# A change to a kernel

A Trainium2 kernel in raw Bass. Each change is traced through the code before it is run; then its result is given, and at the end why.

## The inputs

From the reference program:

~~~python
D_MODEL = 1024
BATCH = 1
SEQ = 256
DEPTH = 2
N_MEM = 256
HEAD_DIM = 64
N_MEM_HEADS = 4
MEM_WIDTH = N_MEM_HEADS * HEAD_DIM
CONV_WIDTH = D_MODEL - MEM_WIDTH
CONV_K = 3
N_Q_HEADS = CONV_WIDTH // HEAD_DIM
N_KV_HEADS = 4
GROUP = N_Q_HEADS // N_KV_HEADS
Q_WIDTH = N_Q_HEADS * HEAD_DIM
KV_WIDTH = N_KV_HEADS * HEAD_DIM
A_PROJ = 3 * CONV_WIDTH + MEM_WIDTH
B_PROJ = Q_WIDTH + MEM_WIDTH
WINDOW = 128
BLOCK = 128
REL_BUCKETS = 32
REL_MAX_DIST = 128
D_FF = ((8 * D_MODEL + 3 * 256 - 1) // (3 * 256)) * 256
N_A = DEPTH // 2
N_B = DEPTH - N_A
EPS = 1e-5
N_MIXERS = 2
N_ML_LAYERS = (DEPTH + 1) // 2
N_NSA_LAYERS = DEPTH // 2
RMS_EPS = 1e-6
LN_EPS = 1e-6
NEG_INF = -1e30
ML_INNER = 2 * D_MODEL
ML_HEADS = 4
ML_DH = ML_INNER // ML_HEADS
ML_CONV = 4
ML_QKV_BLK = 4
ML_NBLK = ML_INNER // ML_QKV_BLK
ML_CHUNK = 64
NSA_HEADS = 16
NSA_GROUPS = 4
NSA_HPG = NSA_HEADS // NSA_GROUPS
NSA_DK = 64
NSA_DV = 64
NSA_INNER = NSA_HEADS * NSA_DV
ROPE_DIM = NSA_DK // 4
def setup_inputs(seed=0):
    out = dict(first_inputs(seed))
    for name, value in second_inputs(seed + 1).items():
        if name != "x":
            out[name + "_2"] = value
    return out
def setup_inputs(seed=0):
    import zlib
    import numpy as np
    out = dict(_drawn_inputs(seed))
    spreads = {}
    factors = {'kv_norm': 3.934,
     'b_sinks': 6.75,
     'mem_norm': 7.967,
     'ml_conv_b_2': 3.077,
     'ml_ln_w_2': 5.395,
     'ml_skip_2': 8.0,
     'nsa_norm_2': 8.0,
     'nsa_b_gate_2': 8.0,
     'nsa_cmp_pe_2': 4.659,
     'final_norm_2': 2.957}
    for name, (base, spread) in spreads.items():
        noise = np.random.default_rng([zlib.crc32(name.encode()), seed]).standard_normal(out[name].shape)
        drawn = base * np.exp(spread * noise) if base else spread * noise
        out[name] = __import__('jax').numpy.asarray(drawn.astype(out[name].dtype))
    for name, factor in factors.items():
        out[name] = (out[name] * factor).astype(out[name].dtype)
    return out
~~~

## The kernel

This version passes the check below. Parts that the changes do not touch are left out, as marked.

~~~python
from contextlib import ExitStack
import numpy as np
import concourse.bass as bass
from concourse import mybir
F32 = mybir.dt.float32
F32R = mybir.dt.float32r
ALU = mybir.AluOpType
ACT = mybir.ActivationFunctionType
AX_X = mybir.AxisListType.X
P = 128
T = 256
D = 1024
KC = D // P
HD = 64
# ... lines 15 to 19 left out
NEG = -1e30
# ... lines 21 to 24 left out
NCMP = 15
# ... lines 26 to 31 left out
for _name, _n in (("mem_norm", 8), ("mix0", 8), ("ffn0", 8), ("kv", 8), ("mix1", 8), ("ffn1", 8), ("final1", 8),
                  ("ml", 8), ("nsa", 8), ("final2", 8), ("aconv", 18), ("mlconv", 64), ("mlconvb", 16), ("lnw", 16),
                  ("skip", 16), ("sinks", 12), ("bif", 1), ("bgate", 48), ("pe", 64), ("cmpmask", 30), ("cmpany", 2)):
# ... lines 35 to 39 left out
        self.u, self.n, self.bank, self.free = u, n, bank, free
# ... lines 41 to 50 left out
        bank = banks[len(out) % len(banks)] if isinstance(banks, list) else banks(e)
# ... lines 52 to 87 left out
def _ml_bank(e):
    kind, c = e
    if kind == "x":
# ... lines 91 to 102 left out
PAIRS = [("mem", 0, c) for c in range(2)] + [("swa", 0, c) for c in range(6)] + [("mem", 1, c) for c in range(2)]
# ... lines 104 to 122 left out
def swa_head(c, h):
    return 6 * (c // 3) + c % 3 + 3 * h
def pair_banks(t):
    return (0, 2) if t < PAIRS_A[1] else (2 * (t % 2), 2 * (t % 2) + 1)
# ... lines 127 to 129 left out
def build(nc, xT, x_d, memT, mem_d, stream, cols_d, ident_d, causal_d, bias_d, swamask_d, rope_d, sel_d, bd_d, mlw_d,
          gsel_d, gatew_d, w1_d, w2_d, rows_d, out):
    with ExitStack() as ctx:
        def sem(name):
            return ctx.enter_context(nc.semaphore(name))
# ... lines 135 to 137 left out
        def region(nbytes):
            at = top[0]
            top[0] += (nbytes + 31) // 32 * 32
            assert top[0] <= room, (top[0], room)
            return at
        def place(name, at, shape, dt=F32):
            return nc.alloc_sbuf_tensor_at(name, shape, dt, offset=base + at)
        def own(name, shape, dt=F32):
            n = int(np.prod(shape[1:])) * 4
            return place(name, region(n), shape, dt)
        raw = own("raw", [P, RAW, 1024])
        wh = own("wh", [P, RING, 1024], F32R)
        wl = own("wl", [P, RING, 1024], F32R)
        x = own("x", [P, 2, D])
        hxa_at = region(16384)
        hxa = place("hxa", hxa_at, [P, KC, 2, T], F32R)
        xsq_at = region(8192)
        xjunk = place("xjunk", xsq_at, [P, D])
        xo = place("xo", hxa_at, [P, D])
        grow2 = place("grow2", xsq_at + 4096, [P, D])
        gw8 = place("gw8", xsq_at + 4096, [P, 2, ML_CH, 32])
        R = own("R", [P, T])
        rm_at = region(T * 4)
        Rm = place("Rm", rm_at, [P, T])
        partner = place("partner", rm_at, [P, T])
        std_at = region(T * 4)
# ... lines 164 to 172 stand in the diff
        warm = eps[:, 3:4]
        gain2 = own("gain2", [P, KC])
        mcol = own("mcol", [P, 8])
        mssq, mstd, mrt = mcol[:, 0:2], mcol[:, 2:4], mcol[:, 4:6]
        ssq = own("ssq", [P, 8, 2])
        std2 = own("std2", [P, 8, 2])
        rt2 = own("rt2", [P, 8, 2])
        rml = own("rml", [P, 2])
        ms = own("ms", [P, 2])
        diag = own("diag", [P, 2, P])
        nmax = own("nmax", [P, 2, 6])
        sums = own("sums", [P, 3, 6])
        coef = own("coef", [P, 3, 6])
        esink = own("esink", [P, 2, 4])
        gates = own("gates", [P, 2, 48])
        gcol = own("gcol", [P, 2, 4])
        vmean = own("vmean", [P, 2])
        gwh = own("gwh", [P, KC, 48], F32R)
        gwl = own("gwl", [P, KC, 48], F32R)
        A = region(16384)
        B = region(16384)
        C = region(17792)
        Dr = region(16384)
        E = region(16384)
        F = region(12 * 384 * 4)
# ... lines 198 to 200 left out
        mem = place("mem", Dr + 8192, [P, KC, T])
# ... lines 202 to 219 left out
        nsinks = place("nsinks", E + 13376, [P, 12])
        biasm = place("biasm", F, [P, 12, 384])
        swamask = place("swamask", Dr + 4096, [P, 384])
# ... lines 223 to 261 left out
        blocks64 = place("blocks64", F, [P, 32 * 4 * NCMP + 4])
        blk = blocks64[:, 0:32 * 4 * NCMP].rearrange("p (v t g c) -> p v t g c", v=2, t=16, g=4)
# ... lines 264 to 274 left out
        h1 = place("h1", E + 11264, [P, 2, 4 * NCMP])
        n_y = place("n_y", E + 11776, [P, T])
        n_e = place("n_e", E + 12800, [P, 2, T])
        kcmp = place("kcmp", E + 14848, [P, 2, NCMP])
        vx = place("vx", E + 8192, [P, 2, 2, 2, HD])
        cs = place("cs", E + 14976, [P, 2, 4, NCMP])
# ... lines 281 to 285 left out
        ps = ctx.enter_context(nc.psum_tensor("ps", [P, 8, 512], F32))
        def col(name, i=0, n=1, rows=slice(0, P)):
            if name == "final1*ml":
                return gain2[:, i:i + 1]
            a = COLS[name][0] + i
            return cols[rows, a:a + n]
        landed = [sem(f"landed{i}") for i in range(RAW)]
        xT_landed = [sem(f"xT_landed{i}") for i in range(2)]
        x_landed, grow1_landed, grow2_landed = sem("x_landed"), sem("grow1_landed"), sem("grow2_landed")
        mem_landed, cols_landed, ident_landed, consts_landed, bias_landed, bd_landed, mlw_landed, w1_landed = (
            sem(n) for n in ("mem_landed", "cols_landed", "ident_landed", "consts_landed", "bias_landed", "bd_landed",
                             "mlw_landed", "w1_landed"))
        wh_ready, wl_ready, unit_done, proj_taken = (
            sem(n) for n in ("wh_ready", "wl_ready", "unit_done", "proj_taken"))
        consts_set, gain2_ready, gw_ready, bias_ready = (
            sem(n) for n in ("consts_set", "gain2_ready", "gw_ready", "bias_ready"))
        x_ready, memx_landed, mssq_ready, mstd_ready, mrt_ready, norms_landed, first_landed, half_hi, half_lo = (
            sem(n) for n in ("x_ready", "memx_landed", "mssq_ready", "mstd_ready", "mrt_ready", "norms_landed",
                             "first_landed", "half_hi", "half_lo"))
        x_turned, ssq_ready, std2_ready, rt2_ready, diag_ready, rrow_made, rrow_ready, x1_ready, out_ready, half_ready, xo_made, last_ready = (
            sem(n) for n in ("x_turned", "ssq_ready", "std2_ready", "rt2_ready", "diag_ready", "rrow_made",
                             "rrow_ready", "x1_ready", "out_ready", "half_ready", "xo_made", "last_ready"))
        xg_ready, ms_ready = sem("xg_ready"), sem("ms_ready")
        hi_ready, lo_ready = sem("hi_ready"), sem("lo_ready")
        swamask_landed = sem("swamask_landed")
        silu_ready, prod_ready, yhi_ready, y_ready, acc_done = (
            sem(n) for n in ("silu_ready", "prod_ready", "yhi_ready", "y_ready", "acc_done"))
        gu_done, h_ready, h_turned = (sem(n) for n in ("gu_done", "h_ready", "h_turned"))
        scores_ready, rowmax_ready, exp_ready, probs_ready, nsinks_ready = (
            sem(n) for n in ("scores_ready", "rowmax_ready", "exp_ready", "probs_ready", "nsinks_ready"))
        turned, pT_copied, pair_out = (sem(n) for n in ("turned", "pT_copied", "pair_out"))
        conv_ready, xconv_ready, qk_ready, qk_copied, v_done, vmean_ready, skip_ready, mbd_ready, gw8_ready, gw8_zeroed = (
            sem(n) for n in ("conv_ready", "xconv_ready", "qk_ready", "qk_copied", "v_done", "vmean_ready",
                             "skip_ready", "mbd_ready", "gw8_ready", "gw8_zeroed"))
        gsel_landed = sem("gsel_landed")
        gq_copied = sem("gq_copied")
        gsum_ready, g_negabs, g_ln, g_ready, g_m, g_em_ready, g_turned, gcol_ready = (
            sem(n) for n in ("gsum_ready", "g_negabs", "g_ln", "g_ready", "g_m", "g_em_ready", "g_turned",
                             "gcol_ready"))
        ml_scored, ml_rows_made, ml_rows_copied, ml_log_decayed, ml_decayed, ml_masked, ml_weighed, v_centred = (
            sem(n) for n in ("ml_scored", "ml_rows_made", "ml_rows_copied", "ml_log_decayed", "ml_decayed",
                             "ml_masked", "ml_weighed", "v_centred"))
        ml_summed, ml_den_ready, ml_squared, ml_parted, ml_part_copied, ml_sq_summed, ml_var_ready, ml_std_ready, ml_normed, ml_done = (
            sem(n) for n in ("ml_summed", "ml_den_ready", "ml_squared", "ml_parted", "ml_part_copied", "ml_sq_summed", "ml_var_ready",
                             "ml_std_ready", "ml_normed", "ml_done"))
        partners_zeroed, k_partners, q_partner, q_cos, q_sin, q_roped = (
            sem(n) for n in ("partners_zeroed", "k_partners", "q_partner", "q_cos", "q_sin", "q_roped"))
        n_scored, n_max, n_cmax, n_exp, n_cexp, n_coef, n_sel, n_win, n_cmp, n_turned, n_copied, n_out, n_zeroed = (
            sem(n) for n in ("n_scored", "n_max", "n_cmax", "n_exp", "n_cexp", "n_coef", "n_sel", "n_win", "n_cmp",
                             "n_turned", "n_copied", "n_out", "n_zeroed"))
        glog_done, glog_copied, glog_turned, glog_ready, gexp_ready = (
# ... lines 337 to 343 stand in the diff
        def z_of(c):
            if c < 2:
                return zpre[:, c, :]
            return zlo[:, c, :] if c < 8 else zhi[:, c - 8, :]
        NEEDS = {}
        for c in range(2):
            NEEDS["mem", 0, c] = PA["K", 0, 1].n + 1
            NEEDS["mem", 1, c] = PB["q", 6 + c].n + 1
        for c in range(6):
            NEEDS["swa", 0, c] = PB["q", c].n + 1
        for c in range(8):
            NEEDS["nsa", c] = PN["q", c].n + 1
        class Chain:
            def __init__(self, eng, s):
                self.eng, self.sem, self.n = eng, s, 0
            def __call__(self, ins):
                ins.then_inc(self.sem, 1)
                self.n += 1
                self.eng.wait_ge(self.sem, self.n)
        block = ctx.enter_context(nc.Block())
        @block.sync
        def _(sp):
# ... lines 366 to 380 left out
            sp.dma_start(mem[:], memT).then_inc(mem_landed, 16)
# ... lines 382 to 415 left out
        def _(pe):
# ... lines 417 to 490 left out
            def rrow(row, bank):
                pe.wait_ge(diag_ready, row + 1)
                for t in range(2):
                    mm = pe.matmul(ps[:, bank, t * P:t * P + P], ones[:], diag[:, t, :], start=True, stop=True)
# ... lines 495 to 535 left out
            def scores(t):
                kind, layer, c = PAIRS[t]
                if t >= 1:
                    pe.wait_ge(exp_ready, t if t < PAIRS_A[1] else t - 1)
                pe.wait_ge(proj_taken, NEEDS[kind, layer, c])
                banks = pair_banks(t)
                for st in range(2):
                    for h in range(2):
                        rows = slice(HD * h, HD * h + HD)
                        if kind == "mem":
# ... lines 546 to 553 left out
            def turn(t):
                kind, layer, c = PAIRS[t]
# ... lines 556 to 558 left out
                for h in range(2):
                    pr = prob[:, t % 2, 512 * h:512 * h + 512]
                    if kind == "mem":
# ... lines 562 to 569 left out
            def values(t):
                kind, layer, c = PAIRS[t]
# ... lines 572 to 574 left out
                if kind == "mem" and layer == 0:
                    pe.wait_ge(proj_taken, PA["V", 0].n + 1)
                for step in range(2):
                    for h in range(2):
                        rows = slice(HD * h, HD * h + HD)
                        pt = pT[:, t % 2, h, :]
                        if kind == "mem":
                            head = slice((2 * c + h) * HD, (2 * c + h) * HD + HD)
                            mm = pe.matmul(ps[rows, 6, 0:T], mv[:, layer, step, head], pt[:, step * T:step * T + T],
# ... lines 584 to 816 left out
            def compress():
                pe.wait_ge(w1_landed, 16)
                pe.wait_ge(blk_ready, 4)
                for t in range(16):
                    for kv in range(2):
                        at = (16 * kv + t) * 4 * NCMP
# ... lines 823 to 825 left out
            def compress_out(kv):
# ... lines 827 to 829 left out
                for g in range(4):
                    h1g = h1[:, kv, g * NCMP:g * NCMP + NCMP]
                    if kv == 0:
                        rows = slice(HD * (g % 2), HD * (g % 2) + HD)
                        mm = pe.matmul(ps[rows, 4, g // 2 * NCMP:g // 2 * NCMP + NCMP], w2[:, 0, :], h1g,
                                       start=True, stop=True)
                    else:
                        for st in range(2):
                            r0 = 2 * HD // 2 * (g % 2) + 32 * st
                            mm = pe.matmul(ps[r0:r0 + NCMP, 4, HD + g // 2 * HD:2 * HD + g // 2 * HD], h1g, w2[:, 1, :],
# ... lines 840 to 873 left out
            def n_scores(p):
# ... lines 875 to 883 left out
                for st in range(2):
# ... lines 885 to 891 left out
                    for h in range(2):
                        rows = slice(HD * h, HD * h + HD)
                        mm = pe.matmul(ps[:, 2 * h, 384 + NCMP * st:384 + NCMP * st + NCMP], nq[rows, p, tok],
# ... lines 895 to 993 left out
        def _(act):
# ... lines 995 to 1012 left out
            def high_pair(src, hx, gain, p):
                for k in (2 * p, 2 * p + 1):
                    act.activation(hx[:, k, 0, :], src[:, k, :], ACT.Copy, scale=col(gain, k)).then_inc(hi_ready, 1)
            def square(q, t, junk=xjunk, src=x):
                act.activation(junk[:], src[:, t, :], ACT.Square, accum_out=ssq[:, q, t:t + 1]).then_inc(ssq_ready, 1)
# ... lines 1018 to 1024 left out
            def root2(q, e):
                act.activation(std2[:, q, :], ssq[:, q, :], ACT.Sqrt, bias=eps[:, e:e + 1], scale=1.0 / D)\
                    .then_inc(std2_ready, 1)
            def highs(hx, gain, stage, turned, banks, before=None):
                for k in range(KC):
# ... lines 1030 to 1035 left out
                    act.activation(hx[:, k, 0, :], ps[:, banks[b], h * T:h * T + T], ACT.Copy,
                                   scale=col(gain, k)).then_inc(hi_ready, 1)
            def attend(a, b, plan, fills, out_plan):
                n = b - a
                done = 0
                for i in range(max(n + 3, len(fills) + 1)):
                    f = fills[i] if i < len(fills) else []
                    cs = [e for e in fills[i - 1] if e[0] == "c"] if 1 <= i <= len(fills) else []
                    if cs:
                        for e in f[:1]:
                            ahead_of(plan[e], e)
                        for e in cs:
# ... lines 1048 to 1050 left out
                    if not cs:
# ... lines 1052 to 1084 left out
                pair_high(a + 6)
                copy_turned(a + 7)
                ahead(PB_OUT["out", 1])
                pair_high(a + 7)
                for k in range(2, KC):
                    ahead(PB_OUT["out", k])
            def exps(t):
                kind, layer, c = PAIRS[t]
                act.wait_ge(rowmax_ready, t + 1)
                if t >= 2:
                    act.wait_ge(turned, t - 1)
                b = t % 2
                banks = pair_banks(t)
                for h in range(2):
                    for st in range(2):
# ... lines 1100 to 1106 stand in the diff
                e.then_inc(exp_ready, 1)
            def copy_turned(t):
                act.wait_ge(turned, t + 1)
                if t >= 2:
                    act.wait_ge(pair_out, t - 1)
                n = 2 * T if PAIRS[t][0] == "mem" else 384
                act.activation(pT[:, t % 2, :, 0:n], ps[:, 4:6, 0:n], ACT.Copy).then_inc(pT_copied, 1)
            def pair_high(t):
                kind, layer, c = PAIRS[t]
                act.wait_ge(pair_out, t + 1)
                act.activation(y[:, c + (6 if kind == "mem" else 0), 0, :], ps[:, 6, 0:T], ACT.Copy)\
                    .then_inc(yhi_ready, 1)
            def high(src, slot, m):
                act.wait_ge(prod_ready, m + 1)
                act.activation(y[:, slot, 0, :], src, ACT.Copy).then_inc(yhi_ready, 1)
            def ffn(plan, f, q, s0, y0, rnd, gain):
# ... lines 1123 to 1131 left out
                def group(g, i=None):
# ... lines 1133 to 1136 left out
                    for t in range(2):
# ... lines 1138 to 1141 left out
                        act.activation(f_s[:, t, :], ps[:, bank + t, 0:T], ACT.Silu, scale=rt2[:, q, t:t + 1])\
# ... lines 1143 to 1194 left out
            for j, e in enumerate(A_PRE):
# ... lines 1196 to 1199 left out
                if 1 <= j <= 4:
                    high_pair(mem, hxm, "mem_norm", j - 1)
                if j and A_PRE[j - 1][0] == "c":
                    high(t_y[:], A_PRE[j - 1][1], A_PRE[j - 1][1])
                if j == 6:
                    act.wait_ge(memx_landed, 16)
                    for t in range(2):
                        act.activation(memx[:, t, :], memx[:, t, :], ACT.Square, accum_out=mssq[:, t:t + 1])\
                            .then_inc(mssq_ready, 1)
                    act.wait_ge(mssq_ready, 2)
                    act.activation(mstd, mssq, ACT.Sqrt, bias=eps[:, 0:1], scale=1.0 / D).then_inc(mstd_ready, 1)
# ... lines 1211 to 1222 left out
            act.activation(warm, eps[:, 0:1], ACT.Exp)
# ... lines 1224 to 1231 left out
            for c in range(ML_CH + 3):
                if c < ML_CH:
                    if c == 0:
# ... lines 1235 to 1238 left out
                        for t in range(2):
                            e = act.activation(std2[:, Q_ML, t:t + 1], ssq[:, Q_ML, t:t + 1], ACT.Sqrt,
                                               bias=eps[:, 1:2], scale=ms[:, t:t + 1])
# ... lines 1242 to 1250 left out
                if 1 <= c <= ML_CH:
                    act.wait_ge(conv_ready, c)
                    act.activation(xconv[:, c - 1, :], cacc[:], ACT.Silu, bias=col("mlconvb", c - 1))\
                        .then_inc(xconv_ready, 1)
                if c == 1:
# ... lines 1256 to 1258 left out
                    for t in range(2):
                        act.activation(x[:, t, :], xg[:, t, :], ACT.Copy, scale=rt2[:, Q_FINAL1, t:t + 1])\
                            .then_inc(x1_ready, 1)
                if c >= 3:
# ... lines 1263 to 1265 left out
                    if b % 4 == 3:
                        act.wait_ge(v_done, b + 1)
                        for st in range(2):
                            act.activation(mvt[:, st, 512 * (b // 4):512 * (b // 4) + 512], ps[:, (2, 7)[st], :],
                                           ACT.Copy, scale=-1.0 / 512, accum_out=vmean[:, st:st + 1])\
                                .then_inc(vmean_ready, 1)
                    act.activation(skipx[:, b, :], xconv[:, b, :], ACT.Copy, scale=col("skip", b))\
# ... lines 1273 to 1279 left out
            link(act.activation(g_e[:], g_n[:], ACT.Exp))
            act.activation(g_e[:], g_e[:], ACT.Ln, bias=eps[0:4, 2:3]).then_inc(g_ln, 1)
            act.wait_ge(g_m, 1)
            act.activation(g_em[32:36, :], g_n[:], ACT.Exp, scale=-1.0).then_inc(g_em_ready, 1)
            ahead(PM["z", 2].u)
            ahead(PM["z", 3].u)
            def decays(h):
# ... lines 1287 to 1289 left out
                act.activation(h_w[:, h % 2, 0:384], h_w[:, h % 2, 0:384], ACT.Exp).then_inc(ml_decayed, 1)
# ... lines 1291 to 1300 left out
            for h in range(ML_HEADS):
# ... lines 1302 to 1329 left out
                act.activation(h_t[:], h_t[:], ACT.Sqrt, bias=eps[:, 1:2]).then_inc(ml_std_ready, 1)
# ... lines 1331 to 1339 left out
            for j, e in enumerate(N_PRE):
                if j == 11:
                    act.wait_ge(h1_sum, 1)
                    act.activation(h1t[:], ps[:, 1, 0:P], ACT.Silu).then_inc(h1_silu, 1)
                ahead_of(PN[e], e)
                if j == 9:
                    act.wait_ge(glog_done, 1)
                    act.activation(glog[:], ps[0:48, 4, T:2 * T], ACT.Copy).then_inc(glog_copied, 1)
                if j == 11:
                    act.wait_ge(glog_ready, 1)
                    act.activation(gates[:], gates[:], ACT.Exp, scale=-1.0).then_inc(gexp_ready, 1)
            def n_exps(t):
                act.wait_ge(n_max, t + 1)
                if t >= 3:
                    act.wait_ge(n_turned, t - 2)
                for st in range(2):
# ... lines 1356 to 1362 stand in the diff
            def n_window(t):
                act.wait_ge(n_coef, t + 1)
                for st in range(2):
                    pr = nprob[:, t % 3, 384 + st * P:512 + 2 * st * P]
                    e = act.activation(pr, pr, ACT.Copy, scale=coef[:, t % 3, 2 + st:3 + st])
                e.then_inc(n_win, 1)
            def n_copy(t):
                act.wait_ge(n_turned, t + 1)
                if t >= 2:
                    act.wait_ge(n_out, t // 2)
                if t % 2 == 0:
                    act.activation(npT[:, 0, 0:512], ps[:, 4, 0:512], ACT.Copy)
                    e = act.activation(npT[:, 0, 512:896], ps[:, 5, 0:384], ACT.Copy)
                else:
                    e = act.activation(npT[:, 1, :].rearrange("p (b c) -> p b c", b=2)[:, :, 0:384],
# ... lines 1378 to 1382 left out
            for p in range(N_PAIRS):
# ... lines 1384 to 1392 left out
                act.activation(cs[:, p % 2, :, :], cs[:, p % 2, :, :], ACT.Exp).then_inc(n_cexp, 1)
# ... lines 1394 to 1398 left out
                if p == 0:
                    act.wait_ge(cmp_sum, 2)
                    act.wait_ge(n_zeroed, 1)
                    for g in range(2):
                        for st in range(2):
                            r = slice(HD * g + 32 * st, HD * g + 32 * st + NCMP)
# ... lines 1405 to 1417 left out
                for e in N_FILL[p]:
                    if e[0] == "z":
                        act.wait_ge(proj_taken, PN[e].n + 1)
                        act.activation(n_e[:, e[1] % 2, :], zs[:, e[1], :], ACT.Tanh, scale=0.5).then_inc(z_tanh, 1)
# ... lines 1422 to 1432 left out
            act.activation(std2[:, Q_FINAL2, 0:1], ssq[:, Q_FINAL2, 0:1], ACT.Sqrt, bias=eps[:, 1:2],
                           scale=1.0 / D).then_inc(std2_ready, 1)
            for half, dst in enumerate((ms[:, 0:1], ssq[:, Q_FINAL2, 1:2])):
                o = slice(512 * half, 512 * half + 512)
                act.wait_ge(x_ready, 4 * 5 + 3 + half)
                act.activation(xjunk[:, o], x[:, 1, o], ACT.Square, accum_out=dst).then_inc(ssq_ready, 1)
            act.wait_ge(ssq_ready, 2 * Q_FINAL2 + 3)
            act.wait_ge(half_ready, 1)
            act.activation(std2[:, Q_FINAL2, 1:2], ssq[:, Q_FINAL2, 1:2], ACT.Sqrt, bias=ms[:, 1:2],
                           scale=1.0 / D).then_inc(std2_ready, 1)
            act.wait_ge(rt2_ready, Q_FINAL2 + 2)
            act.wait_ge(xo_made, 2)
            act.activation(xo[:, 640:D], xo[:, 640:D], ACT.Copy, scale=rt2[:, Q_FINAL2, 1:2]).then_inc(last_ready, 1)
# ... lines 1446 to 1448 left out
        def _(dve):
            link = Chain(dve, dve_chain)
# ... lines 1451 to 1457 left out
            def lows(src, hx, gain, stage, k0=0, k1=KC):
                for k in range(k0, k1):
                    dve.wait_ge(hi_ready, 8 * stage + k + 1)
                    dve.scalar_tensor_tensor(out=hx[:, k, 1, :], in0=src[:, k, :], scalar=col(gain, k),
                                             in1=hx[:, k, 0, :].bitcast(F32), op0=ALU.mult, op1=ALU.subtract)\
                        .then_inc(lo_ready, 1)
            def lows_turned(hx, gain, stage, banks):
                for k in range(KC):
                    b, h = TURN_AT[k]
                    dve.wait_ge(hi_ready, 8 * stage + (1, 3, 3, 4, 6, 6, 8, 8)[k])
                    dve.scalar_tensor_tensor(out=hx[:, k, 1, :], in0=ps[:, banks[b], h * T:h * T + T],
                                             scalar=col(gain, k), in1=hx[:, k, 0, :].bitcast(F32), op0=ALU.mult,
# ... lines 1470 to 1474 left out
            def diagonal(r):
                for t in range(2):
                    e = dve.tensor_scalar(diag[:, t, :], ident[:], r[:, t:t + 1], None, ALU.mult)
# ... lines 1478 to 1482 left out
            def take_from(u, bank, dst, r, scale=None):
                dve.wait_ge(unit_done, u + 1)
                src = ps[:, bank, 0:T]
                if scale is None:
                    dve.tensor_tensor(dst, src, r[:], ALU.mult).then_inc(proj_taken, 1)
                else:
                    dve.scalar_tensor_tensor(out=dst, in0=src, scalar=scale, in1=r[:], op0=ALU.mult,
# ... lines 1490 to 1494 left out
            def take(c, dst, r, scale=None):
                take_from(c.u, c.bank, dst, r, scale)
# ... lines 1497 to 1502 left out
            def residual(rnd, u_last, order=BY_HALF):
                for p, (t, half) in enumerate(order):
# ... lines 1505 to 1509 left out
                    dve.tensor_tensor(x[:, t, o], x[:, t, o], ps[:, 2 * t + half, :], ALU.add).then_inc(x_ready, 1)
# ... lines 1511 to 1529 left out
                    for e in fills[i] if i < len(fills) else []:
                        ahead_of(plan[e], e)
                        take_fill(e)
                    if i >= max(n, len(fills)):
                        ahead(out_plan["out", done])
                        done += 1
                for k in range(done, KC - 1):
                    ahead(out_plan["out", k])
            def maxima(t):
                kind, layer, c = PAIRS[t]
                nm = nmax[:, t % 2, 0:4]
                dve.wait_ge(scores_ready, t + 1)
                if kind == "mem":
                    for h in range(2):
                        sa = ps[:, pair_banks(t)[h], :].rearrange("p (s m) -> p s m", s=2)
# ... lines 1545 to 1558 stand in the diff
                if PAIRS[t][0] == "swa":
                    link(dve.tensor_tensor(sums[:, b, 0:4], sums[:, b, 0:4], esink[:, b, :], ALU.add))
                link(dve.reciprocal(coef[:, b, 0:4], sums[:, b, 0:4]))
                for h in range(2):
                    for st in range(2):
                        o = slice(st * T, st * T + T) if PAIRS[t][0] == "mem" else slice(st * P, st * P + P + st * P)
                        pr = prob[:, b, 512 * h + o.start:512 * h + o.stop]
                        e = dve.tensor_scalar(pr, pr, coef[:, b, 2 * h + st:2 * h + st + 1], None, ALU.mult)
                e.then_inc(probs_ready, 1)
            def pair_low(t):
                kind, layer, c = PAIRS[t]
                low_part(ps[:, 6, 0:T], c + (6 if kind == "mem" else 0), Y_OF_PAIR[t])
            def ffn(plan, f, q, s0, y0, rnd, u_last, gain, stage, between, later=None):
                u0 = plan["gu", 0, 0]
                def ahead_at(u, i):
# ... lines 1574 to 1631 left out
            dve.tensor_tensor(gain2[:], col("final1", 0, KC), col("ml", 0, KC), ALU.mult).then_inc(gain2_ready, 1)
# ... lines 1633 to 1635 left out
            def take_a(e):
# ... lines 1637 to 1641 left out
                elif e[0] == "qm":
                    take(c, qm[:, e[1], :], R, scale=SCALE)
# ... lines 1644 to 1650 left out
                link(dve.tensor_scalar(t_y[:], cu[:, 0:T], col("aconv", j), None, ALU.mult))
                for tap in (1, 2):
                    link(dve.scalar_tensor_tensor(out=t_y[:], in0=cu[:, tap:tap + T],
                                                  scalar=col("aconv", 6 * tap + j), in1=t_y[:], op0=ALU.mult,
                                                  op1=ALU.add))
# ... lines 1656 to 1658 left out
            for j, e in enumerate(A_PRE):
# ... lines 1660 to 1679 left out
                if 1 <= j <= 4:
                    lows(mem, hxm, "mem_norm", 1, 2 * j - 2, 2 * j)
# ... lines 1682 to 1702 left out
            dve.tensor_scalar(nsinks[:], col("sinks", 0, 12), -1.0, None, ALU.mult).then_inc(nsinks_ready, 1)
# ... lines 1704 to 1706 left out
            def take_q(c):
                take(PB["q", c], qm[:, c, :], R, scale=SCALE)
# ... lines 1709 to 1743 left out
            def score_weights():
                dve.wait_ge(mlw_landed, 16)
                link(dve.tensor_tensor(wkr, wkr, bdc[:, 0:ML_CH, :].unsqueeze(2).to_broadcast([P, ML_CH, 4, 4]), ALU.mult))
                link(dve.tensor_reduce(m4[:], wkr, AX_X, ALU.add))
                dve.tensor_tensor(mbd[:].rearrange("p c (b s) -> p c b s", s=4),
                                  blkmask.unsqueeze(1).to_broadcast([P, ML_CH, 32, 4]),
                                  m4[:].unsqueeze(2).to_broadcast([P, ML_CH, 32, 4]), ALU.mult).then_inc(mbd_ready, 1)
            def gate_sum_weights():
                link(dve.tensor_tensor(wifr, wifr, bdc.unsqueeze(2).to_broadcast([P, 3 * ML_CH, 8, 4]), ALU.mult))
                link(dve.tensor_reduce(g8[:], wifr, AX_X, ALU.add))
                dve.wait_ge(gw8_zeroed, 1)
                dve.tensor_tensor(gw8[:, 0, :, 0:8], g8[:, 0:ML_CH, :], g8[:, ML_CH:2 * ML_CH, :], ALU.add)
# ... lines 1756 to 1765 left out
            def centre(h):
                for st in range(2):
                    dve.wait_ge(vmean_ready, 2 * h + st + 1)
                    v = mvt[:, st, 512 * h:512 * h + 512]
                    e = dve.tensor_scalar(v, ps[:, (2, 7)[st], :], vmean[:, st:st + 1], None, ALU.add)
# ... lines 1771 to 1773 left out
            for c in range(ML_CH + 4):
                if c < ML_CH:
# ... lines 1776 to 1801 left out
                    link(dve.tensor_scalar(cacc[:], xp[:, 0:T], col("mlconv", c), None, ALU.mult))
                    for tap in (1, 2, 3):
                        e = dve.scalar_tensor_tensor(out=cacc[:], in0=xp[:, tap:tap + T],
                                                     scalar=col("mlconv", ML_CH * tap + c), in1=cacc[:],
                                                     op0=ALU.mult, op1=ALU.add)
# ... lines 1807 to 1820 left out
            dve.tensor_scalar(g_i[:], ps[0:4, 3, 0:T], col("bif", rows=slice(0, 4)), None, ALU.add)
            link(dve.tensor_scalar(g_f[:], ps[32:36, 3, 0:T], col("bif", rows=slice(32, 36)), None, ALU.add))
# ... lines 1823 to 1828 left out
            link(dve.tensor_tensor_scan(g_F[:], g_f[:], g_n[:], 0.0, ALU.mult, ALU.add))
# ... lines 1830 to 1832 left out
            link(dve.tensor_tensor(g_n[:], g_F[:], g_M[:], ALU.add))
# ... lines 1834 to 1837 left out
            def decays(h):
                dve.wait_ge(ml_rows_made, h + 1)
                w = h_w[:, h % 2, :]
                dve.tensor_scalar(w[:, 0:T], ps[:, 2, 0:T], gcol[:, 0, h:h + 1], 0.0, ALU.add, ALU.min)
                dve.tensor_scalar(w[:, T:T + P], ps[:, 2, P:T], gcol[:, 1, h:h + 1], 0.0, ALU.add, ALU.min)\
# ... lines 1843 to 1865 left out
            def add_skip(h):
# ... lines 1867 to 1869 left out
                dve.tensor_tensor(xc, xc, h_sq[:], ALU.add).then_inc(ml_done, 1)
# ... lines 1871 to 1883 left out
            for h in range(ML_HEADS):
# ... lines 1885 to 1928 left out
                for c in range(4):
                    if h == ML_HEADS - 1 and c == 2:
                        gated(9, 11)
                    e = dve.scalar_tensor_tensor(out=h_sq[:, c, :], in0=ps[:, 6 + c // 2, c % 2 * T:c % 2 * T + T],
                                                 scalar=col("lnw", 4 * h + c), in1=h_a[:], op0=ALU.mult,
# ... lines 1934 to 1947 left out
            def rotate():
                dve.wait_ge(k_partners, 16 * 4 * 5)
                p4 = nqr[:, 3:7, :]
                dve.tensor_tensor(p4, p4, rope[:, 1, :].unsqueeze(1).to_broadcast([P, 4, T]), ALU.mult)
                link(dve.tensor_tensor(kk[:], kk[:], rope[:, 0, :].unsqueeze(1).to_broadcast([P, 4, T]), ALU.mult))
                dve.tensor_tensor(kk[:], kk[:], p4, ALU.add).then_inc(q_roped, 4)
                dve.tensor_tensor(nqr[:, 7, :], nqr[:, 7, :], rope[:, 1, :], ALU.mult)
                link(dve.tensor_tensor(nqr[:, 0, :], nq[:, 0, :], rope[:, 0, :], ALU.mult))
                dve.tensor_tensor(nqr[:, 0, :], nqr[:, 0, :], nqr[:, 7, :], ALU.add).then_inc(q_roped, 1)
            for j, e in enumerate(N_PRE):
# ... lines 1958 to 1967 left out
                if j == 11:
                    dve.wait_ge(gexp_ready, 1)
                    link(dve.tensor_scalar(gates[:], gates[:], 1.0, None, ALU.add))
                    link(dve.reciprocal(gates[:], gates[:]))
                    for st in range(2):
                        g0 = gates[:, st, :].rearrange("p (h r) -> p r h", r=3)[:, 0, :]
                        b = dve.tensor_scalar(g0, g0, col("cmpany", st), None, ALU.mult)
                    link(b)
                    dve.wait_ge(cmp_sum, 1)
                    dve.tensor_copy(kcmp[:].rearrange("p k c -> p (k c)"), ps[:, 4, 0:2 * NCMP])\
# ... lines 1978 to 1982 left out
                elif e[0] == "q":
                    take(c, nq[:, e[1], :], R, scale=SCALE)
                elif j:
                    take(c, {"kc": kraw, "vc": vraw, "ks": ks, "kw": kw}[e[0]][:, e[1], :], R)
                if j == 9:
                    dve.wait_ge(glog_turned, 1)
                    for st in range(2):
                        b = dve.scalar_tensor_tensor(out=gates[:, st, :], in0=ps[:, 4, 64 + 48 * st:112 + 48 * st],
                                                     scalar=rt2[:, Q_NSA, st:st + 1], in1=col("bgate", 0, 48),
                                                     op0=ALU.mult, op1=ALU.add)
                    b.then_inc(glog_ready, 1)
                if j == 10:
                    dve.wait_ge(h1_turned, 1)
                    dve.tensor_copy(h1[:], ps[:, 2, 0:P].rearrange("p (v c) -> p v c", v=2)[:, :, 0:4 * NCMP])\
                        .then_inc(h1_ready, 1)
            def take_n(e):
                if e[0] == "q":
                    take(PN[e], nq[:, e[1], :], R, scale=SCALE)
                else:
# ... lines 2002 to 2020 stand in the diff
            def n_cmp_probs(p):
                dve.wait_ge(n_cexp, p + 1)
                h = nsa_head(2 * p)
                c4 = cs[:, p % 2, :, :]
                link(dve.tensor_reduce(csum[:, p % 2, :], c4, AX_X, ALU.add))
                link(dve.reciprocal(ccoef[:, p % 2, :], csum[:, p % 2, :]))
                cf = ccoef[:, p % 2, :].rearrange("p (h s) -> p h s", h=2)
                link(dve.tensor_tensor(cf, cf, gates[:, :, 3 * h:3 * h + 13:12].rearrange("p s h -> p h s"), ALU.mult))
                if p == 0:
                    dve.wait_ge(n_zeroed, 1)
                if p >= 2:
                    dve.wait_ge(n_turned, 2 * p - 3)
                dve.tensor_tensor(pc[:, p % 2, :].rearrange("p (x k) -> p x k", k=32)[:, :, 0:NCMP], c4,
                                  ccoef[:, p % 2, :].unsqueeze(2).to_broadcast([P, 4, NCMP]), ALU.mult)\
                    .then_inc(n_cmp, 1)
            def n_probs(t):
# ... lines 2037 to 2041 left out
                link(dve.reciprocal(cf, sums[:, t % 3, 0:4]))
# ... lines 2043 to 2050 left out
            def n_gate(c):
                dve.wait_ge(z_tanh, c + 1)
                dve.scalar_tensor_tensor(out=zs[:, c, :], in0=n_e[:, c % 2, :], scalar=1.0, in1=zs[:, c, :], op0=ALU.add,
                                         op1=ALU.mult).then_inc(z_silu, 1)
                dve.wait_ge(z_silu, c + 1)
# ... lines 2056 to 2108 left out
            def add(p):
# ... lines 2110 to 2115 left out
                dve.tensor_tensor(x[:, t, o], x[:, t, o], ps[:, 2 * t + half, :], ALU.add).then_inc(x_ready, 1)
# ... lines 2117 to 2120 left out
            add(0)
            add(1)
# ... lines 2123 to 2127 left out
            for half in range(2):
                o = slice(512 * half, 512 * half + 512)
                add(2 + half)
                dve.wait_ge(x_ready, 4 * 5 + 3 + half)
                dve.tensor_tensor(xo[:, o], x[:, 1, o], grow2[:, o], ALU.mult).then_inc(xo_made, 1)
                if half == 0:
                    dve.wait_ge(ssq_ready, 2 * Q_FINAL2 + 2)
                    dve.tensor_scalar(ms[:, 1:2], ms[:, 0:1], 1.0 / D, EPS2, ALU.mult, ALU.add).then_inc(half_ready, 1)
# ... lines 2136 to 2139 left out
        def _(pool):
            pool.wait_ge(unit_done, PF0["gu", 0, 0])
            for dst, src in ((causal[:], causal_d), (rope[:], rope_d), (sel4[:], sel_d),
# ... lines 2143 to 2145 left out
            pool.dma_start(swamask[:], swamask_d).then_inc(swamask_landed, 16)
            pool.wait_ge(swamask_landed, 16)
            for h in range(12):
                pool.wait_ge(unit_done, PF0["gu", 0, 0] + 8 + 4 * h)
                pool.dma_start(biasm[:, h, :], bias_d[:, h, :]).then_inc(bias_landed, 16)
                pool.wait_ge(bias_landed, 16 * (h + 1))
                nc.gpsimd.tensor_tensor(biasm[:, h, :], biasm[:, h, :], swamask[:], ALU.add).then_inc(bias_ready, 1)
# ... lines 2153 to 2159 left out
            def skip(h):
# ... lines 2161 to 2163 left out
                nc.gpsimd.tensor_tensor(xc, xc, h_sq[:], ALU.add).then_inc(ml_done, 1)
# ... lines 2165 to 2175 left out
            def blocks(kv, kc):
                view = (kraw, vraw)[kv][:, kc, :].rearrange("p (b a q) -> p a b q", a=8, q=2)
                for par in range(2):
                    rows = slice(HD * par, HD * par + HD)
                    pos = col("pe", 32 * kv, 32, rows).rearrange("p (a q) -> p a q", q=2)
                    for q in range(2):
                        for th in range(2):
                            e = nc.gpsimd.tensor_tensor(
                                blk[HD * q:HD * q + HD, kv, 8 * th:8 * th + 8, 2 * kc + par, :],
                                view[rows, :, th:th + NCMP, q],
                                pos[:, 8 * th:8 * th + 8, q].unsqueeze(2).to_broadcast([HD, 8, NCMP]), ALU.add)
# ... lines 2187 to 2190 left out
            nc.gpsimd.memset(blocks64[:, 32 * 4 * NCMP:32 * 4 * NCMP + 4], 0.0).then_inc(partners_zeroed, 1)
# ... lines 2192 to 2199 left out
            for c in range(1, N_PAIRS):
# ... lines 2201 to 2207 left out
                nc.gpsimd.tensor_tensor(nqr[:, c, :], nqr[:, c, :], partner[:], ALU.add).then_inc(q_roped, 1)
def stream_units(a):
# ... lines 2210 to 2218 left out
    def ffn(i):
        g, u, d = a["w_gate"][i], a["w_up"][i], a["w_down"][i]
        def group(n):
            c = slice(2 * P * n, 2 * P * n + 2 * P)
            gu = np.concatenate([g[:, c], u[:, c]], 1)
# ... lines 2224 to 2230 left out
    def head_cols(heads):
        return np.concatenate([np.arange(h * HD, h * HD + HD) for h in heads])
# ... lines 2233 to 2246 left out
    pairs = [head_cols([swa_head(c, 0), swa_head(c, 1)]) for c in range(6)] + [np.arange(768 + P * c, 896 + P * c)
# ... lines 2248 to 2254 left out
    for kind, c in PM:
        chunk(w, c * P + (2048 if kind == "z" else 0))
# ... lines 2257 to 2273 left out
def lay_out(a):
    f = np.float32
    cols = np.zeros((P, NCOLS), f)
# ... lines 2277 to 2279 left out
    def col(v):
        return np.asarray(v).reshape(-1, P).T
    put("mem_norm", col(a["mem_norm"]))
    put("mix0", col(a["norm_mix"][0]))
    put("mix1", col(a["norm_mix"][1]))
    put("ffn0", col(a["norm_ffn"][0]))
    put("ffn1", col(a["norm_ffn"][1]))
    put("kv", col(a["kv_norm"]))
    put("final1", col(a["final_norm"]))
    put("ml", col(a["ml_norm_2"][0]))
    put("nsa", col(a["nsa_norm_2"][0]))
    put("final2", col(a["final_norm_2"]))
    put("aconv", np.concatenate([col(a["a_conv_w"][0, t]) for t in range(3)], 1))
    put("mlconv", np.concatenate([col(a["ml_conv_w_2"][0, t]) for t in range(4)], 1))
    put("mlconvb", col(a["ml_conv_b_2"][0]))
    put("lnw", col(a["ml_ln_w_2"][0]))
    put("skip", col(a["ml_skip_2"][0]))
# ... lines 2297 to 2302 left out
    put("pe", np.concatenate([pe, pe], 0))
    pos = np.arange(T).reshape(2, P).T
    ends = 16 * np.arange(NCMP) + 31
    put("cmpmask", np.where(ends[None, None, :] <= pos[:, :, None], 0, NEG).reshape(P, 30))
    put("cmpany", (pos >= 31).astype(f))
    q = np.arange(P)[:, None]
    j = np.arange(P)[None, :]
    dist = np.concatenate([q - j, q + P - j, q - j], 1)
    ok = (dist >= 0) & (dist < P)
    dd = np.maximum(dist, 0)
    large = 16 + (np.log(np.maximum(dd, 1).astype(f) / f(16)) / f(np.log(8.0)) * f(16)).astype(np.int32)
    bucket = np.where(dd < 16, dd, np.minimum(large, 31))
    bias = np.asarray(a["rel_bias"])[bucket].transpose(0, 2, 1)
    inv = f(500000.0) ** (-np.arange(0, 16, 2, dtype=f) / f(16))
    ang = np.arange(T, dtype=f)[:, None] * inv[None, :].astype(f)
    rope = np.zeros((P, 2, T), f)
# ... lines 2319 to 2324 left out
    sel = np.zeros((36, 4, P), f)
    for h in range(4):
        sel[h, h] = sel[32 + h, h] = 1
    bd = np.zeros((P, ML_CH, P), f)
# ... lines 2329 to 2333 left out
    wkr = np.repeat(qkv[1].transpose(1, 0, 3, 2).reshape(32, 1, -1), 4, 1).reshape(P, -1)
    w = np.asarray(a["ml_w_if_2"])[0].reshape(3, ML_CH, 32, 4, 8)
    wifr = np.repeat(w.transpose(2, 0, 1, 4, 3).reshape(32, 1, -1), 4, 1).reshape(P, -1)
    own = np.repeat(np.repeat(np.eye(32, dtype=f), 4, 0), 4, 1)
    mlw = np.concatenate([bdc, wkr, wifr, own], 1)
    gsel = np.zeros((P, 36), f)
    for part in range(4):
        for m in range(4):
            gsel[32 * part + m, m] = gsel[32 * part + 4 + m, 32 + m] = 1
    gatew = np.asarray(a["nsa_w_in_2"])[0][:, 3584:3632].reshape(KC, P, 48).transpose(1, 0, 2)
    w1 = np.asarray(a["nsa_cmp_w1_2"])[0].reshape(2, 16, P, P).transpose(2, 0, 1, 3)
    w2 = np.asarray(a["nsa_cmp_w2_2"])[0].transpose(1, 0, 2)
    return {
        "xT": np.asarray(a["x"])[0].reshape(T, KC, P).transpose(2, 1, 0),
        "x": np.asarray(a["x"])[0].reshape(2, P, D).transpose(1, 0, 2),
# ... lines 2349 to 2355 stand in the diff
def kernel(**inputs):
    from concourse import bacc
    from concourse.bass_utils import run_bass_kernel_spmd
    arrays = lay_out({k: np.asarray(v) for k, v in inputs.items()})
    arrays = {f"{k}_dram": np.ascontiguousarray(v) for k, v in arrays.items()}
    nc = bacc.Bacc("TRN2", target_bir_lowering=False, num_devices=1)
    args = [nc.dram_tensor(k, v.shape, mybir.dt.from_np(v.dtype), kind="ExternalInput").ap()
            for k, v in arrays.items()]
    out = nc.dram_tensor("out_dram", (P, 2, D), F32, kind="ExternalOutput").ap()
    build(nc, *args, out)
    r = run_bass_kernel_spmd(nc, [arrays], core_ids=[0])
    got = np.asarray(r.results[0]["out_dram"])
    return np.ascontiguousarray(got.transpose(1, 0, 2).reshape(1, T, D))
~~~

## The check

Each version is built for the chip and then run in the instruction-level simulator with its race detector on. The run must end, and the outputs must be finite and agree with the reference within bounds. A version can fail by a data race, a semaphore race, a deadlock, NaN or inf, wrong values, a read of memory that it has not written, or a refusal by the build. The simulator fills memory that was never written with NaN and refuses most reads of bytes that still belong to an earlier tile. The race detector takes semaphore waits and drains, with what follows from them, as order. Queue order serves between TensorE's matmuls and transposes, except in the row-tile case below; on another engine it does not order a compute instruction's write after an earlier compute instruction's read, whatever the distance. It also counts as data races, when nothing orders them, two engines on one PSUM bank and 32-partition quadrant, reads included; two matmuls from different row tiles of one tiling mode into one bank and quadrant; and two Pool instructions in which different Q7 cores both read or both write the same 16 partitions, the cores being counted from each operand's start partition. A wait on an engine's compute instruction covers its earlier compute instructions. Most reads of SBUF or PSUM bytes last written under another tensor's name are refused, padding included.

## Change 1, to the kernel above

~~~diff
--- before.py
+++ after.py
@@ -164,9 +164,8 @@
         cols = own("cols", [P, NCOLS])
         ident = own("ident", [P, P])
         ones = own("ones", [P, P])
-        causal = own("causal", [P, P])
+        causal = own("causal", [P, 2 * P])
         rope = own("rope", [P, 2, T])
-        region(P * 4)
         sel4 = own("sel4", [36, 4, P])
         w2 = own("w2", [P, 2, HD])
         eps = own("eps", [P, 4])
@@ -337,7 +336,7 @@
             sem(n) for n in ("glog_done", "glog_copied", "glog_turned", "glog_ready", "gexp_ready"))
         blk_ready, h1_sum, h1_silu, h1_turned, h1_ready, cmp_sum, cmp_ready = (
             sem(n) for n in ("blk_ready", "h1_sum", "h1_silu", "h1_turned", "h1_ready", "cmp_sum", "cmp_ready"))
-        z_tanh, z_silu = (sem(n) for n in ("z_tanh", "z_silu"))
+        z_tanh, z_silu, cs_made = (sem(n) for n in ("z_tanh", "z_silu", "cs_made"))
         dve_chain, act_chain, out_stored = sem("dve_chain"), sem("act_chain"), sem("out_stored")
         def em_of(h):
             return ps[:, (7, 3)[h], 0:T] if h < 2 else ps[:, 4, T:2 * T]
@@ -1100,7 +1099,8 @@
                         o = slice(st * T, st * T + T) if kind == "mem" else slice(st * P, st * P + P + st * P)
                         j = 2 * h + st
                         e = act.activation(prob[:, b, 512 * h + o.start:512 * h + o.stop], ps[:, banks[h], o], ACT.Exp,
-                                           bias=nmax[:, b, j:j + 1], accum_out=sums[:, b, j:j + 1])
+                                           bias=nmax[:, b, j:j + 1], scale=1.0 if kind == "mem" else -1.0,
+                                           accum_out=sums[:, b, j:j + 1])
                     if kind == "swa":
                         e = act.activation(esink[:, b, 2 * h:2 * h + 2], nmax[:, b, 2 * h:2 * h + 2], ACT.Exp,
                                            bias=col("sinks", swa_head(c, h)))
@@ -1356,7 +1356,7 @@
                     o = slice(st * P, st * P + P + st * P)
                     for b in range(2):
                         e = act.activation(nprob[:, t % 3, 384 * b + o.start:384 * b + o.stop],
-                                           ps[:, 2 * (t % 2) + b, o], ACT.Exp,
+                                           ps[:, 2 * (t % 2) + b, o], ACT.Exp, scale=-1.0,
                                            bias=nmax[:, t % 2, 2 * b + st:2 * b + st + 1],
                                            accum_out=sums[:, t % 3, 2 * b + st:2 * b + st + 1])
                 e.then_inc(n_exp, 1)
@@ -1545,14 +1545,15 @@
                         e = dve.tensor_reduce(nm[:, 2 * h:2 * h + 2], sa, AX_X, ALU.max, negate=True)
                     e.then_inc(rowmax_ready, 1)
                     return
-                h0 = swa_head(c, 0)
-                sa = ps[:, 2 * (t % 2):2 * (t % 2) + 2, 0:384]
-                nm = nm.rearrange("p (h s) -> p h s", h=2)
-                link(dve.tensor_tensor(sa, sa, biasm[:, h0:h0 + 4:3, :], ALU.add))
-                dve.tensor_reduce(nm[:, :, 0], sa[:, :, 0:P], AX_X, ALU.max, negate=True)
-                link(dve.tensor_reduce(nm[:, :, 1], sa[:, :, P:384], AX_X, ALU.max, negate=True))
-                dve.tensor_tensor(nm, nm, nsinks[:, h0:h0 + 4:3].unsqueeze(2).to_broadcast([P, 2, 2]), ALU.min)\
-                    .then_inc(rowmax_ready, 1)
+                for h in range(2):
+                    head = swa_head(c, h)
+                    for st in range(2):
+                        o = slice(st * P, st * P + P + st * P)
+                        sa = ps[:, pair_banks(t)[h], o]
+                        e = dve.tensor_tensor_reduce(out=sa, in0=sa, in1=biasm[:, head, o], scale=-1.0,
+                                                     scalar=nsinks[:, head:head + 1], op0=ALU.add, op1=ALU.min,
+                                                     accum_out=nm[:, 2 * h + st:2 * h + st + 1])
+                e.then_inc(rowmax_ready, 1)
             def probs(t):
                 b = t % 2
                 dve.wait_ge(exp_ready, t + 1)
@@ -2002,19 +2003,21 @@
                     take(PN[e], zs[:, e[1], :], R)
             def n_maxima(t):
                 dve.wait_ge(n_scored, t + 1)
-                both = ps[:, 2 * (t % 2):2 * (t % 2) + 2, :]
-                diag = both.rearrange("p a (i c) -> p a i c", c=T)[:, :, :, 0:P]
-                dve.tensor_tensor(diag, diag, causal[:].unsqueeze(1).unsqueeze(1).to_broadcast([P, 2, 2, P]), ALU.add)                    .then_inc(dve_chain, 1)
-                link.n += 1
                 if t >= 4:
                     dve.wait_ge(n_cmp, t // 2 - 1)
-                link(dve.tensor_tensor(cs[:, t // 2 % 2, 2 * (t % 2):2 * (t % 2) + 2, :].rearrange("p s n -> p (s n)"),
-                                       ps[:, 2 * (t % 2), 384:384 + 2 * NCMP], col("cmpmask", 0, 2 * NCMP), ALU.add))
-                nm = nmax[:, t % 2, 0:4].rearrange("p (a s) -> p a s", s=2)
-                dve.tensor_reduce(nm[:, :, 0], both[:, :, 0:P], AX_X, ALU.max, negate=True)
-                dve.tensor_reduce(nm[:, :, 1], both[:, :, P:384], AX_X, ALU.max, negate=True).then_inc(n_max, 1)
+                dve.tensor_tensor(cs[:, t // 2 % 2, 2 * (t % 2):2 * (t % 2) + 2, :].rearrange("p s n -> p (s n)"),
+                                  ps[:, 2 * (t % 2), 384:384 + 2 * NCMP], col("cmpmask", 0, 2 * NCMP), ALU.add)\
+                    .then_inc(cs_made, 1)
+                for b in range(2):
+                    for st in range(2):
+                        sa = ps[:, 2 * (t % 2) + b, st * P:st * P + P + st * P]
+                        e = dve.tensor_tensor_reduce(out=sa, in0=sa, in1=causal[:, P - st * P:2 * P], scale=-1.0,
+                                                     scalar=-NEG, op0=ALU.add, op1=ALU.min,
+                                                     accum_out=nmax[:, t % 2, 2 * b + st:2 * b + st + 1])
+                e.then_inc(n_max, 1)
             def n_cmp_shift(p):
                 c4 = cs[:, p % 2, :, :]
+                dve.wait_ge(cs_made, 2 * p + 2)
                 link(dve.tensor_reduce(csum[:, p % 2, :], c4, AX_X, ALU.max))
                 dve.tensor_tensor(c4, c4, csum[:, p % 2, :].unsqueeze(2).to_broadcast([P, 4, NCMP]), ALU.subtract)\
                     .then_inc(n_cmax, 1)
@@ -2349,7 +2352,7 @@
         "memT": np.asarray(a["mem"])[0].reshape(T, KC, P).transpose(2, 1, 0),
         "mem": np.asarray(a["mem"])[0].reshape(2, P, D).transpose(1, 0, 2),
         "stream": stream_units(a), "cols": cols, "ident": np.eye(P, dtype=f),
-        "causal": np.where(j <= q, 0, NEG).astype(f), "bias": bias, "swamask": np.where(ok, 0, NEG).astype(f),
+        "causal": np.concatenate([np.zeros((P, P), f), np.where(j <= q, 0, NEG).astype(f)], 1), "bias": bias, "swamask": np.where(ok, 0, NEG).astype(f),
         "rope": rope, "sel": sel, "bd": bd, "mlw": mlw, "gsel": gsel, "gatew": gatew, "w1": w1, "w2": w2,
         "rows": np.stack([np.broadcast_to(np.asarray(a[n]), (P, D)) for n in ("final_norm", "final_norm_2")]),
     }
~~~

### Trace

1. The hunks in order.
   - Layout: `causal` grows from [P, P] to [P, 2 * P], and the unnamed `region(P * 4)` after `rope` goes.
   - Semaphores: `cs_made` is added.
   - `exps`: Exp gets `scale=-1.0` for "swa" pairs and 1.0 for "mem" pairs.
   - `n_exps`: Exp gets `scale=-1.0`.
   - `maxima`, swa branch: one add, two reduces and a min become four `tensor_tensor_reduce`, in place in PSUM, with `nsinks` as `scalar`.
   - `n_maxima`: the add over `diag`, its `dve_chain` increment and two reduces become four `tensor_tensor_reduce`. The `cs` add increments `cs_made`.
   - `n_cmp_shift`: a wait on `cs_made` is added.
   - `lay_out`: `causal` gets 128 zero columns in front.

2. Layout. Before: causal 512 bytes, rope 2 * 256 * 4 = 2048, hole 512, together 3072. After: causal 1024, rope 2048, together 3072. So `sel4` and all later offsets stay, and the total does not change. The removed region had no name, so no tensor lived in it through a printed `place`. `rope` moves up by 512 bytes, but every use goes by name. The Pool DMA `(causal[:], causal_d)` fills all 256 columns, since the DRAM array becomes [P, 256] from the concatenate.

3. Could another reader of `causal` break on the wider shape? The printed readers are all in `n_maxima`. The mLSTM mask lies in left-out lines. However, `h_w` takes `ps[:, 2, 0:T]` as a row along the free axis and `gcol[:, 0, h:h + 1]` per partition. Its 384 columns are 256 for the first partition tile and 128 for the second, so keys sit on partitions. That needs the upper triangle, while `causal` has `j <= q` with queries on partitions. A use of it there is therefore improbable, though the deciding lines are left out.

4. Mask slices in `n_maxima`. For st = 0, `sa` is columns 0:128, and the mask is `causal[:, 128:256]`, the triangle, 128 wide. For st = 1, `sa` is columns 128:384, and the mask is `causal[:, 0:256]`, 128 zeros and then the triangle. The old `diag` view, with c = 256 and 0:P, took columns 0:128 and 256:384. The same elements are masked, in both banks.

5. Sign arithmetic. With scale -1, the instruction writes v = -(s + mask), and the accumulator is min over v starting at `scalar`. For n the start is `-NEG` = 1e30, so the result is -max(s + mask), which is what `negate=True` with max gave. A masked element is v = 1e30. Exp then computes exp(-1 * v + nmax) = exp(s + mask - max), and a masked one is exp(-1e30), zero. Every row has its diagonal, so the maximum is finite. This reading has the scale before the reduction; the Trainium skill does not give this instruction's formula, and the code's two sign changes agree only with that order.

6. Swa arithmetic. The start value is `nsinks[:, head:head + 1]` = -sink, and the min gives min(-max, -sink), as the old `ALU.min` did for each of the two st columns. `esink` is exp(nmax + sink), unchanged. Old columns were (h s) at 2h + st; new ones are `2 * h + st`. Old heads were `h0:h0 + 4:3`, which are h0 and h0 + 3; `swa_head(c, h)` adds 3 * h, the same two. Mem pairs keep the plain PSUM scores, and their Exp keeps scale 1.0.

7. Do the banks agree? `maxima` now uses `pair_banks(t)[h]`. The two mem pairs of layer 0 come first in PAIRS, and the value of `PAIRS_A` is left out. `exps` reads `ps[:, banks[h], o]` with the same `pair_banks(t)`, so producer and consumer agree; where t is past `PAIRS_A[1]` the pair is 2 * (t % 2) and the next bank, as the old slice had.

8. Operands. in0 and out are fp32 PSUM, in1 is fp32 SBUF, and the scalar is a [P, 1] SBUF column in `maxima` and the number `-NEG` in `n_maxima`. The PSUM page allows the Vector engine one PSUM tensor input, and there is only one. A 4-byte write to PSUM is allowed. All operands begin at partition 0, so the start-quadrant hang does not arise. Widths are 128 against 128 and 256 against 256. In-place input and output have the same pattern, and a PSUM operand rules out the two-port mode.

9. Does `nsinks` have an order before its first read? It is written on DVE with `.then_inc(nsinks_ready, 1)`. The waiter is left out, but only DVE reads `nsinks` in the printed lines. The old code read it on DVE after two links; the new code reads it at once for the first swa pair. A wait on a later DVE compute instruction covers earlier ones. What lies between the write and `maxima` is unprinted, so the semaphore made for this purpose is the likely closing.

10. Ordering among the new instructions. The four in `maxima` touch disjoint column ranges and disjoint `nm` columns, so the dropped links had nothing left to guard. The `e.then_inc(rowmax_ready, 1)` sits on the last, and a wait on it covers the earlier three. WAR on `nmax[:, t % 2]`: ACT read it in `exps(t - 2)`, and `scores(t)` waits `exp_ready` at t or t - 1, both covering exps 0 to t - 2. `maxima` waits `scores_ready` t + 1, so the order carries over.

11. The same in `n_maxima`. DVE waits `n_scored` t + 1. PE's waits for rewriting the bank are left out and untouched, and the first access under that wait is still a DVE access to those same banks. `n_max` is on the last instruction and thus covers the `cs` add, which reads columns 384:414; these do not meet 0:384.

12. Is `cs` ordered? The old `link` put a wait after the write. Now `n_cmp_shift(p)` waits `cs_made` 2 * p + 2. At p = 0 that is 2, after t = 0 and 1; at p = 3 it is 8, after t = 6 and 7; for the last p = 7 it is 16, after t = 15. One increment per t, all on DVE, so the wait is exact. It cannot hang unless the call preceded `n_maxima(2p + 1)`, in which case the passing code would read an unwritten half. For reuse at t = 4, `n_cmp` 1 covers the read of pair 0's `cs`, and that wait stays ahead of the write.

13. Chain count. The removed `.then_inc(dve_chain, 1)` leaves together with `link.n += 1`, and the `link` on the `cs` add goes whole. The Chain counter thus still equals the semaphore. A semaphore more keeps the visible names under the 256 on the core, of which some are reserved.

14. Weighing. No fault has followed from the printed lines. The riskiest new access is the unlinked `cs` write read by `n_cmp_shift`, closed by `dve.wait_ge(cs_made, 2 * p + 2)`. What remains open is the pointer as the start value, the place of the scale in the fused instruction, and the hidden wait for `nsinks`. The forecast is a pass; failing that, wrong values from the fused instruction's formula.

Verdict before the run: it passes the check (chance of passing: 81 in 100).

### Result

The version passed the check. It also gave the right result on a Trainium2 chip.

## Why change 1 passed

A near version failed with a data race:

~~~text
PsumBankConflict: PSUM bank conflict (core 0): Activation READ(ps) and the earlier DVE READ(ps) both use PSUM bank 0, partitions 0-31, and nothing orders them: the earlier instruction is DVE instruction #897 and engine Activation is only synchronized with DVE instructions through #896.
Prior Instruction I-8812 : DVE TensorTensor out=[dt.float32@cs_162_set:[[120, 128], [1, 30]]] in=[dt.float32@ps_set+384:[[4096, 128], [1, 30]], dt.float32@cols_61_set+335:[[367, 128], [1, 30]]] op=AluOpType.add  update:S[cs_made]++1
[cut]
~~~

From that version to this one:

~~~diff
--- before.py
+++ after.py
@@ -2004,4 +2004,9 @@
             def n_maxima(t):
                 dve.wait_ge(n_scored, t + 1)
+                if t >= 4:
+                    dve.wait_ge(n_cmp, t // 2 - 1)
+                dve.tensor_tensor(cs[:, t // 2 % 2, 2 * (t % 2):2 * (t % 2) + 2, :].rearrange("p s n -> p (s n)"),
+                                  ps[:, 2 * (t % 2), 384:384 + 2 * NCMP], col("cmpmask", 0, 2 * NCMP), ALU.add)\
+                    .then_inc(cs_made, 1)
                 for b in range(2):
                     for st in range(2):
@@ -2011,9 +2016,4 @@
                                                      accum_out=nmax[:, t % 2, 2 * b + st:2 * b + st + 1])
                 e.then_inc(n_max, 1)
-                if t >= 4:
-                    dve.wait_ge(n_cmp, t // 2 - 1)
-                e = dve.tensor_tensor(cs[:, t // 2 % 2, 2 * (t % 2):2 * (t % 2) + 2, :].rearrange("p s n -> p (s n)"),
-                                      ps[:, 2 * (t % 2), 384:384 + 2 * NCMP], col("cmpmask", 0, 2 * NCMP), ALU.add)
-                e.then_inc(cs_made, 1)
             def n_cmp_shift(p):
                 c4 = cs[:, p % 2, :, :]
~~~

The easiest place to break is the mask add in `n_maxima`, which reads `ps[:, 2 * (t % 2), 384:384 + 2 * NCMP]`. Those columns do not meet the 0:384 that `n_exps` reads, but they lie in the same PSUM bank. The PSUM page and the check both count two engines on one bank and quadrant as a conflict, reads included.

ACT starts on the bank after `act.wait_ge(n_max, t + 1)`. Here the `cs` add is issued before the four `tensor_tensor_reduce`, and `e.then_inc(n_max, 1)` sits on the last of them. By the check's rule a wait on an engine's compute instruction covers its earlier compute instructions, so the wait on `n_max` also covers the add's PSUM read.

In the near version the add followed `e.then_inc(n_max, 1)`. The message names that add, DVE #897, with `update:S[cs_made]++1`, and says Activation is synchronized only through #896. That is likely the reduce carrying `n_max`. An Activation read of bank 0, likely `n_exps`, thus met an unordered DVE read.

The second new risk is `cs` without its `link`. `dve.wait_ge(cs_made, 2 * p + 2)` replaces it: one increment per t, so both halves of pair p are written before the reduce.

The trace in hindsight. The forecast was right. Step 11 decided it: `n_max` is on the last instruction "and thus covers the `cs` add". It then argues from "these do not meet 0:384", true as columns (384 to 413 against 0 to 383) but no protection: the conflict is by bank and quadrant, as the near run shows.

Step 14 ranks the `cs` read in SBUF as riskiest; the near run shows the PSUM bank was at least as exposed.

Step 12's values 2, 8 and 16 fit pairs 0, 3 and 7. Step 2's 3072 bytes agree on both sides.

Step 3 guessed at the mLSTM mask and step 9 at the hidden `nsinks` wait, both on left-out lines. The pass settles these for the simulator, and with them step 5's scale before the reduction and that a pointer is accepted as `scalar`; the chip's right result supports the formula there too.

To carry over. When a Vector read of PSUM is moved around the instruction that releases its bank to ScalarE, check that it is issued before the instruction carrying that increment; disjoint columns of the same bank and quadrant do not protect it, even read against read.
